# A change to a kernel

A Trainium2 kernel in raw Bass. Each change is traced through the code before it is run; then its result is given, and at the end why.

## The inputs

From the reference program:

~~~python
D_MODEL = 1024
BATCH = 1
SEQ = 512
DEPTH = 2
N_MIXERS = 2
N_HGRN_LAYERS = (DEPTH + 1) // 2
N_ATTN_LAYERS = DEPTH // 2
HGRN_EXPAND = 128
HGRN_HEADS = D_MODEL // HGRN_EXPAND
HGRN_KEY_DIM = HGRN_EXPAND
HGRN_VAL_DIM = D_MODEL // HGRN_HEADS
HGRN_QK_WIDTH = HGRN_HEADS * HGRN_KEY_DIM
HGRN_V_WIDTH = HGRN_HEADS * HGRN_VAL_DIM
HGRN_IN_WIDTH = 2 * HGRN_QK_WIDTH + 2 * HGRN_V_WIDTH
HGRN_CHUNK = 64
ATTN_HEAD_DIM = 128
DILATED_GROUPS = ((128, 1), (512, 4), (2048, 16))
HEADS_PER_GROUP = 4
N_GROUPS = len(DILATED_GROUPS)
ATTN_HEADS = HEADS_PER_GROUP * N_GROUPS
ATTN_WIDTH = ATTN_HEADS * ATTN_HEAD_DIM
ROPE_THETA = 10000.0
D_FF = ((8 * D_MODEL // 3 + 255) // 256) * 256
NORM_EPS = 1e-6
DEPTH_2 = 1
NSA_HEADS = 8
NSA_KV_GROUPS = 2
NSA_HPG = NSA_HEADS // NSA_KV_GROUPS
NSA_HEAD_DIM = 64
N_NSA_BRANCH = 3
CMP_LEN = 32
CMP_STRIDE = 16
CMP_HIDDEN = 128
SLC_LEN = 64
SLC_TOPK = 16
WINDOW = 512
Q_BLOCK = 128
FORCE_SCORE = 1.0e4
GLA_HEADS = 4
GLA_DK = 64
def setup_inputs(seed=0):
    out = dict(first_inputs(seed))
    for name, value in second_inputs(seed + 1).items():
        if name != "x":
            out[name + "_2"] = value
    return out
def setup_inputs(seed=0):
    import zlib
    import numpy as np
    out = dict(_drawn_inputs(seed))
    spreads = {}
    factors = {'hgrn_out_norm': 3.049,
     'norm_mix_2': 3.783,
     'cmp_pe_k_2': 8.0,
     'cmp_pe_v_2': 22.821,
     'gla_gate_b_2': 3.461,
     'gla_norm_2': 7.57,
     'norm_ffn_2': 12.243}
    for name, (base, spread) in spreads.items():
        noise = np.random.default_rng([zlib.crc32(name.encode()), seed]).standard_normal(out[name].shape)
        drawn = base * np.exp(spread * noise) if base else spread * noise
        out[name] = jnp.asarray(drawn.astype(out[name].dtype))
    for name, factor in factors.items():
        out[name] = (out[name] * factor).astype(out[name].dtype)
    return out
~~~

## The kernel

This version passes the check below. Parts that the changes do not touch are left out, as marked.

~~~python
import concourse.bass as bass
from concourse import mybir
from contextlib import ExitStack
F32 = mybir.dt.float32
R32 = mybir.dt.float32r
U32 = mybir.dt.uint32
ALU = mybir.AluOpType
ACT = mybir.ActivationFunctionType
AX = mybir.AxisListType
P = 128
T = 512
D = 1024
DC = D // P
TT = T // P
# ... lines 15 to 17 left out
C = 128
NCH = T // C
LEVELS = 7
# ... lines 21 to 26 left out
HD = 64
# ... lines 28 to 55 left out
SPLIT_AT = {unit: n for n, unit in enumerate(SPLIT)}
def split_use(section, k, i=None, per=0):
    n = SPLIT_AT[(section, k)]
    done = n + 1 if i is None else i * per + (n + 1)
    if n < 2:
        return n % 2, done, None
    last, lk = SPLIT[n - 2]
    free = FIRST[last] + lk + 1
    return n % 2, done, free if i is None else i * per + free
def ring_use(section, k, i=None, per=0):
    n = FIRST[section] + k
    count = 16 * (n // RING + 1)
    return n % RING, count if i is None else i * (16 * per // RING) + count
def program(nc, a, out):
    names = """x_loaded norm_consts consts_loaded w_hi w_lo u_tmp u_hi u_lo_even u_lo_odd g_full g_hi g_lo o_full o_hi o_lo
        m_full m_hi m_lo spilled reloaded nsa_consts w_used h_ready sq_ready sq_sum ms_ready rstd lb_steps
        sig_f sig_q sig_g vf_ready forget key query silu_g log_f cum dec_in dec_out chunk_decay
        x_ready vt_ps vt_ready kt_ps kt_ready score_ps scores st_ps states o_ps o_sq o_ms o_rstd o_scaled
        gate_norm up_norm gate_sig gate_silu stored credit
        av_ready raw_ready rope_cos rope_sin qk_ready sc_ps sc_masked sc_max sc_negmax p_exp p_logsum
        p_recip lse lse_diag p_norm pt_ps pt_ready lse_ps lse_rows ao_ps mix_max1 mix_max mix_diff mix_exp mix_sum1
        mix_sum mix_recip mix_weight ao_raw ao_ready
        nt_ready nrot_ps nrope_cos nrope_sin nrope ntm_ready ngate_ready gv_ready cmp_loaded kvpe_zero kvpe hid_ps
        hid_sig hid kc_ps kc_ready vc_ps vbd cs_ps cs_masked cs_max cs_sub cs_exp cs_sum cs_rec cs_gate cs_valid cs_w
        ct_ps ct_ready co_ps oa_ready ns_ps ns_masked ns_max ns_neg ns_exp nt_ps npt_ready no_ps n_rec n_w ns_scaled
        oa_acc gz_ps z_b z_abs z_exp z_ln z_min log_a gr_sig gr_silu gb_ready mg_sig mg_a
        merged""".split()
    with ExitStack() as ctx:
        def sb(name, *shape):
            return ctx.enter_context(nc.sbuf_tensor(name, [P, *shape], F32))
        s = {n: ctx.enter_context(nc.semaphore(n)) for n in names}
        w_ready = [ctx.enter_context(nc.semaphore(f"w_ready{r}")) for r in range(RING)]
        LINE = 1024
        base = (nc.sbuf_base + 31) // 32 * 32
        arena_at = (base + 511) // 512 * 512
        us_at = (arena_at + 4 * ARENA + LINE - 1) // LINE * LINE
        ctx.enter_context(nc.sbuf_tensor("below", [P, (arena_at - base) // 4], F32))
        arena = sb("arena", ARENA)
        ctx.enter_context(nc.sbuf_tensor("between", [P, (us_at - arena_at) // 4 - ARENA], F32))
        h = arena[:, H_AT:ARENA].rearrange("p (c t) -> p c t", c=DC)
        hid = nc.alloc_sbuf_tensor_at("hid", [P, 2, HC, T], R32, offset=arena_at)
        us = ctx.enter_context(nc.sbuf_tensor("u_split", [P, 2, DC, T], R32))
        ws = ctx.enter_context(nc.sbuf_tensor("w_split", [P, 2, 2, SLOT], R32))
        ring = sb("ring", RING, SLOT)
        rs = sb("rs_norm", T)
# ... lines 101 to 107 stand in the diff
        gbias, start = small[:, 4:6], small[:, 8:12]
        mixer_consts = sb("mixer_consts", 2 * T + 9 * P)
        cos_a = mixer_consts[:, P:P + T]
        sin_a = mixer_consts[:, P + T:P + 2 * T]
        win_mask = mixer_consts[:, P + 2 * T:P + 4 * T].rearrange("p (b n) -> p b n", b=TT)
        res_mask = sb("res_mask_sb", 2, P)
        rot_n, cos_n, sin_n = mixer_consts[:, 0:P], cos_a, sin_a
        at = P + 2 * T
        cmp_mask = mixer_consts[:, at:at + 2 * TT * NB].rearrange("p (k n) -> p k n", k=2)
        pos_kv = mixer_consts[:, at + 256:at + 320].rearrange("p (k n) -> p k n", k=2)
        gw2 = mixer_consts[:, at + 320:at + 576]
        ps = ctx.enter_context(nc.psum_tensor("ps", [P, 8, 512], F32))
        def views(used=0):
            at = [used]
            def take(*shape):
                n = 1
                for x in shape:
                    n *= x
                v = arena[:, at[0]:at[0] + n]
                at[0] += n
                assert at[0] <= ARENA, at[0]
                if len(shape) == 2:
                    v = v.rearrange("p (a b) -> p a b", a=shape[0])
                if len(shape) == 3:
                    v = v.rearrange("p (a b c) -> p a b c", a=shape[0], b=shape[1])
                return v
            return take
        take = views(used=2 * HC * T)
        sq_, sf_, sg_ = take(T), take(T), take(T)
        vf, fg, key0, qry0, lf = take(T), take(T), take(T), take(T), take(T)
        key = [key0, arena[:, 8 * T:9 * T]]
        qry = [qry0, arena[:, 9 * T:10 * T]]
        sgl, bcum = take(T), take(T)
        dec = take(LEVELS + 2, T)
        vT = take(NCH, C)
        kT = take(NCH, C)
        sc_mat = take(T)
        st = take(NCH, P)
        chd = take(NCH)
# ... lines 147 to 149 left out
        L_END, L_STATE = LEVELS, LEVELS + 1
# ... lines 151 to 200 left out
        KOFF = [0, 4 * P, 7 * P, 9 * P]
# ... lines 202 to 204 left out
        gdec = [take(LEVELS + 2, T) for _ in range(2)]
        gkT = take(2, 3 * P)
        gchd = take(2, NCH)
        gsc, gst = take(T), take(NCH, P)
        gsig = take(2, T)
        gsr = take(HEADS_G, T)
        GO_AT = (2 + 2 * (LEVELS + 2)) * T + 6 * P + 2 * NCH + T + NCH * P + 6 * T
# ... lines 212 to 216 left out
        def tokens(g, b):
            return slice(b * P, (b + 1) * P) if g == 0 else slice(b, T, RESIDUES)
# ... lines 219 to 221 left out
        constants = ((gains, "gains"), (ones, "ones"), (ident, "ident"), (lvl_mask, "lvl_mask"), (reset, "reset"),
                     (lbl, "lbl"), (hgain, "hgain"), (cos_a, "cos_a"), (sin_a, "sin_a"),
                     (win_mask, "win_mask"), (res_mask, "res_mask"),
                     (gbias, "gbias"), (ggain, "ggain"))
        ALL_CONSTANTS = 16 * (len(constants) - 2)
        @block.sync
        def _(sp):
            for c in range(DC):
                sp.dma_start(h[:, c], a["x"][:, c]).then_inc(s["x_loaded"], 16)
            for dst, name in constants[:2]:
                sp.dma_start(dst[:], a[name]).then_inc(s["norm_consts"], 16)
            for name, units, width in SECTIONS:
                w, n0 = a["w_" + name], FIRST[name]
                k0 = 0
                if n0 == 0:
                    for k in range(RING):
                        sp.dma_start(ring[:, k, 0:width], w[k]).then_inc(w_ready[k], 16)
                    for dst, const in constants[2:]:
                        sp.dma_start(dst[:], a[const]).then_inc(s["consts_loaded"], 16)
                    k0 = RING
                loops = (units - k0) // RING
                if loops > 1:
                    with sp.Fori(0, loops) as i:
                        for k in range(k0, k0 + RING):
                            r = (n0 + k) % RING
                            sp.wait_ge(s["w_used"], i * RING + (n0 + k - RING + 1))
                            sp.dma_start(ring[:, r, 0:width], w[bass.ds(i * RING + k, 1)].rearrange("a p n -> (a p) n")
                                         ).then_inc(w_ready[r], 16)
                    k0 += loops * RING
                for k in range(k0, units):
# ... lines 252 to 257 stand in the diff
            return head + n if isinstance(head, int) else (head[0], head[1] + n)
        def hgrn_unit(head, k):
            return ("hgrn", 4 * head + k) if isinstance(head, int) else ("hgrn", 4 * head[1] + k, head[0], 8)
        def over_heads(engine, body):
            with engine.Fori(0, (HEADS_H - 2) // 2) as i:
                body((i, 0))
                body((i, 1))
            body(HEADS_H - 2)
            body(HEADS_H - 1)
        H_CREDIT = 2
        def h_done(k, n):
            return 8 * k + n + 1 + H_CREDIT
        NORM_AFTER = [None, 0, 2, 3, 5, 6, 7, 9]
        NORM_INPUT = [0, 1, 2, 3, None, 4, 5, None]
        @block.tensor
        def _(pe):
            def plain(section, k, rhs, bank, i=None, per=0, first=True, last=True, n=8):
                r, v = ring_use(section, k, i, per)
                pe.wait_ge(w_ready[r], v)
                for c in range(n):
                    m = nc.tensor.matmul(ps[:, bank], ring[:, r, c * P:(c + 1) * P], rhs(c),
                                         start=first and c == 0, stop=last and c == n - 1)
                return m
            def unit(section, k, act, bank, i=None, per=0, n=8, ready=None):
                r, v, _ = split_use(section, k, i, per)
                pe.wait_ge(s["w_lo"], v)
                for c in range(n):
                    if ready is not None:
                        ready(c)
                    w = slice(c * P, (c + 1) * P)
                    nc.tensor.matmul(ps[:, bank], ws[:, 0, r, w], act[:, 0, c], start=c == 0, stop=False)
                    nc.tensor.matmul(ps[:, bank], ws[:, 0, r, w], act[:, 1, c], start=False, stop=False)
                    m = nc.tensor.matmul(ps[:, bank], ws[:, 1, r, w], act[:, 0, c], start=False, stop=c == n - 1)
# ... lines 291 to 309 left out
            def ffn(f, k_upd, m):
                for half in range(2):
                    gu, down, G = f"gu{f}{'ab'[half]}", f"down{f}{'ab'[half]}", HC * (2 * f + half)
                    def tile(j, i=None, ready=None):
                        at = G + j + 1 if i is None else i * 2 + (G + j + 1)
                        pe.wait_ge(s["g_full"], at)
                        if ready is not None:
                            pe.wait_ge(s["h_ready"], h_done(k_upd - 1, DC - 2))
                        used(unit(gu, 2 * j, us, 2 * (j % 2), i, 4, ready=ready))
                        if ready is not None:
                            mean_square((1, 3, 6)[f])
                            pe.wait_ge(s["h_ready"], h_done(k_upd - 1, DC - 1))
                        used(unit(gu, 2 * j + 1, us, 2 * (j % 2) + 1, i, 4))
                    tile(0, ready=None if half else u_chunk(m))
                    tile(1)
                    with pe.Fori(0, (HC - 3) // 2) as i:
                        tile(2, i)
                        tile(3, i)
                    tile(HC - 1)
                    def hid_chunk(c):
                        pe.wait_ge(s["g_lo"], G + c + 1)
                    with pe.Fori(0, DC // 4) as i:
                        for j in range(4):
                            pe.wait_ge(s["h_ready"], i * 4 + (8 * (k_upd + half) + j + 1))
                            used(unit(down, j, hid, 4 + j % 2, i, 4, n=HC, ready=hid_chunk if j == 0 else None))
            BANK = (1, 0, 2, 3)
            FREED = ("sig_f", "query", "silu_g", "vf_ready")
            def hgrn_project(head, k, ready=None):
                name, first, *loop = hgrn_unit(head, k)
                if head != 0:
# ... lines 340 to 354 stand in the diff
                    m = nc.tensor.matmul(ps[:, 6, c * C:(c + 1) * C], keys(c), values(c), start=True, stop=True)
                m.then_inc(s["st_ps"], 1)
            def chunk_outputs(head, it, values, sc, stv, dv, rows):
                pe.wait_ge(s["scores"], cnt(head, 8, 8))
                pe.wait_ge(s["states"], cnt(head, 3, 3))
                pe.wait_ge(s["x_ready"], cnt(it, 9, 9))
                for c in range(NCH):
                    t = slice(c * C, (c + 1) * C)
                    m = nc.tensor.matmul(ps[:, 7, t], values(c), sc[:, t], start=True, stop=c == 0)
                    if c:
                        m = nc.tensor.matmul(ps[:, 7, t], stv[rows, c], dv[rows, L_STATE, t], start=False, stop=True)
                m.then_inc(s["o_ps"], 1)
            def output_mean_square(head, sq):
                pe.wait_ge(s["o_sq"], cnt(head, 1, 1))
                nc.tensor.matmul(ps[:, 6], ones[:], sq, start=True, stop=True).then_inc(s["o_ms"], 1)
            ALL = slice(0, P)
            def hgrn_head(head):
                nxt, nxt2 = later(head, 1), later(head, 2)
                pe.wait_ge(s["vf_ready"], cnt(head, 1, 1))
                pe.wait_ge(s["o_rstd"], cnt(head, 2, 2))
                for c in range(NCH):
# ... lines 376 to 381 stand in the diff
                for c in range(NCH - 1):
                    m = nc.tensor.transpose(ps[:, 6, c * C:(c + 1) * C], dec[:, L_END, c * C:(c + 1) * C], ident[:])
                m.then_inc(s["kt_ps"], 1)
                if head != HEADS_H - 1:
                    hgrn_project(nxt, 2)
                pe.wait_ge(s["kt_ready"], cnt(head, 1, 1))
                chunk_states(lambda c: kT[:, c], lambda c: vT[:, c])
                if head != HEADS_H - 1:
                    hgrn_project(nxt, 3)
                chunk_outputs(head, head, lambda c: vT[:, c], sc_mat, st, dec, ALL)
                if not isinstance(head, int):
                    hgrn_project(nxt2, 0)
                output_mean_square(head, osq)
                if not isinstance(head, int):
                    hgrn_project(nxt2, 1)
            pe.wait_ge(s["norm_consts"], 32)
            mean_square(0)
            for k in range(4):
                hgrn_project(0, k, ready=None if k else u_chunk(0))
            for k in range(2):
                hgrn_project(1, k)
            pe.wait_ge(s["consts_loaded"], ALL_CONSTANTS)
            over_heads(pe, hgrn_head)
            project("hgrn_out", 0, hid, s["o_lo"], credit=1)
            ffn(0, 1, 1)
            def by_tokens(o, rr, per, width, c0, toks, first, last):
                for cc in range(per):
                    w = slice(cc * width, (cc + 1) * width)
                    uh, ul = us[:, 0, c0 + cc, toks], us[:, 1, c0 + cc, toks]
# ... lines 411 to 460 left out
            def attn_core(j):
                for g in range(GROUPS):
                    pe.wait_ge(s["p_norm"], 2 * j + 1 + (g > 0))
                    for b in range(TT):
                        for half in range(2 if g == 0 else 1):
                            m = nc.tensor.transpose(SC_BANKS[g][:, b, half * P:(half + 1) * P],
                                                    SC[g][:, b, half * P:(half + 1) * P], ident[:])
                    m.then_inc(s["pt_ps"], 1)
                for g in range(GROUPS):
                    hd = slice(j * P, (j + 1) * P)
# ... lines 471 to 484 left out
                for g, bank in enumerate((2, 3, 7)):
                    for b in range(TT):
                        m = nc.tensor.matmul(ps[:, bank, b * P:(b + 1) * P], ones[:], dgl[:, g * TT + b],
# ... lines 488 to 550 left out
            for x in range(2):
                pe.wait_ge(s["kvpe"], 8 * (x + 1))
                pe.wait_ge(s["nt_ready"], 12 + x)
                bank = 1 - x
                for l in range(16):
                    m = nc.tensor.matmul(ps[:, bank, 0:2 * NB], w1[:, x, l], kvp[:, x, l], start=l == 0, stop=l == 15)
# ... lines 557 to 571 left out
            for tt in range(TT):
                for hh in range(HEADS_N):
                    rows = slice(hh // 4 * HD, hh // 4 * HD + HD)
                    m = nc.tensor.matmul(cs[:, hh // 4, tt, hh % 4], qraw[rows, hh % 4, tt * P:(tt + 1) * P], kc[rows],
# ... lines 576 to 579 left out
            for b in range(2):
                for k in range(4):
                    tt, g = divmod(b * 4 + k, 2)
                    m = nc.tensor.transpose(ps[:, 6 + b, k * P:(k + 1) * P],
                                            sC[:, tt, 4 * g:4 * g + 4].rearrange("p h n -> p (h n)"), ident[:])
# ... lines 585 to 593 left out
            def nsa_scores(e):
                hh, x = divmod(e, 2)
                rows = slice(hh // 4 * HD, hh // 4 * HD + HD)
# ... lines 597 to 603 left out
                for tt in range(TT):
                    m = nc.tensor.matmul(base[:, BOFF[tt]:BOFF[tt] + (tt + 1) * P], qrot[rows, hh % 4, tt * P:(tt + 1) * P],
                                         kr[rows, x, 0:(tt + 1) * P], start=True, stop=True)
                m.then_inc(s["ns_ps"], 1)
            def nsa_transposes(e):
                base = ps[:, 3 * (e % 2):3 * (e % 2) + 3].rearrange("p a n -> p (a n)")
                for tt in range(TT):
                    pe.wait_ge(s["ns_scaled"], 4 * e + tt + 1)
                    for k in range(tt + 1):
                        at = KOFF[k] + (tt - k) * P
                        m = nc.tensor.transpose(base[:, at:at + P], prob[:, e % 2, OFF[tt] + k * P:OFF[tt] + (k + 1) * P],
                                                ident[:])
                m.then_inc(s["nt_ps"], 1)
            def nsa_values(e):
# ... lines 618 to 621 left out
                vcols = slice(x * P + hh // 4 * HD, x * P + hh // 4 * HD + HD)
                rows = slice(hh % 2 * HD, hh % 2 * HD + HD)
                for k in range(TT):
                    m = nc.tensor.matmul(ps[rows, 6 + hh % 2, k * P:T], vsw[:, k, vcols],
# ... lines 626 to 641 left out
            for hh in range(HEADS_G):
                p, I = hh // 2, HEADS_H + hh
                rows = slice(hh % 2 * HD, hh % 2 * HD + HD)
                dv = gdec[p]
                vals = lambda c: vG[:, c, hh * P:(hh + 1) * P]
                chunk_scores(I, HEADS_H + p, dv, kg[:, p], qg[:, p], rows, first_x=hh % 2 == 0)
                if hh % 2 == 0:
                    if hh:
                        pe.wait_ge(s["o_rstd"], 2 * I + 2)
                    pe.wait_ge(s["x_ready"], 9 * (HEADS_H + p) + 8)
                    for c in range(NCH - 1):
                        m = nc.tensor.transpose(ps[:, 6, c * C:(c + 1) * C], dv[:, L_END, c * C:(c + 1) * C], ident[:])
# ... lines 654 to 662 left out
                chunk_outputs(I, HEADS_H + p, vals, gsc, gst, dv, rows)
# ... lines 664 to 686 left out
        def _(act):
            def hi(section, k, i=None, per=0):
# ... lines 689 to 691 left out
                if free is not None:
# ... lines 693 to 695 left out
            def norm(n, nxt=None):
# ... lines 697 to 708 left out
                if m is None:
# ... lines 710 to 735 left out
            def ffn(f, nxt):
                for half in range(2):
                    gu, down, G = f"gu{f}{'ab'[half]}", f"down{f}{'ab'[half]}", HC * (2 * f + half)
                    def tile(j, i=None):
                        x = j % 2
                        at = lambda v, per: v if i is None else i * per + v
                        last = j == HC - 1
                        hi(down, 0) if last else hi(gu, 2 * j + 2, i, 4)
                        act.wait_ge(s["gate_norm"], at(G + j + 1, 2))
                        nc.scalar.activation(sgate[:, x], gnorm[:, x], ACT.Sigmoid).then_inc(s["gate_sig"], 1)
                        hi(down, 1) if last else hi(gu, 2 * j + 3, i, 4)
                        act.wait_ge(s["g_full"], at(G + j + 3, 2))
                        dst = hid[:, 0, j] if i is None else hid[:, 0, bass.ds(i * 2 + j, 1)].rearrange("p a t -> p (a t)")
# ... lines 749 to 758 left out
            def decay_exps(it, dv, part):
                lo, hi, ready = ((5, 7, 2), (3, 5, 4), (0, 3, 7), (7, 8, 8))[part]
                act.wait_ge(s["dec_in"], cnt(it, 8, ready))
                nc.scalar.activation(dv[:, lo:hi], dv[:, lo:hi], ACT.Exp).then_inc(s["dec_out"], 1)
            def state_exps(it, cum, dv, ends):
                act.wait_ge(s["cum"], cnt(it, 1, 1))
                nc.scalar.activation(dv[:, L_STATE], cum, ACT.Exp).then_inc(s["dec_out"], 1)
                act.wait_ge(s["dec_out"], cnt(it, 5, 5))
                nc.scalar.copy(ends, dv[:, L_STATE, C - 1::C]).then_inc(s["chunk_decay"], 1)
# ... lines 768 to 777 left out
            def hgrn_sigmoid(head, k, dst, done):
                src = (1, 0, 2)[k]
                act.wait_ge(s["w_used"], cnt(head, 4, FIRST["hgrn"] + k + 1))
                if head != 0 and k:
                    act.wait_ge(s[("", "query", "silu_g")[k]], cnt(later(head, -1), 1, 1))
                nc.scalar.activation(dst, ps[:, src], ACT.Sigmoid).then_inc(s[done], 1)
# ... lines 784 to 807 left out
            def hgrn_head(head):
# ... lines 809 to 814 left out
                nc.scalar.copy(vT, ps[:, 6].rearrange("p (c t) -> p c t", c=NCH)).then_inc(s["vt_ready"], 1)
# ... lines 816 to 820 left out
                nc.scalar.copy(kT[:, 0:3], ps[:, 6, 0:3 * C].rearrange("p (c t) -> p c t", c=3)).then_inc(s["kt_ready"], 1)
# ... lines 822 to 865 left out
            for j in range(HPG):
# ... lines 867 to 896 left out
                for g, bank in enumerate((2, 3, 7)):
                    act.wait_ge(s["lse_ps"], 3 * j + g + 1)
                    dst = lrow[:, g].rearrange("p (b m) -> p b m", b=TT if g == 0 else P)
                    nc.scalar.copy(dst, natural(g, ps[:, bank])).then_inc(s["lse_rows"], 1)
# ... lines 901 to 954 left out
            for g in range(2):
                for k in range(4):
                    rows = slice(32 * k, 32 * k + 32)
                    nc.scalar.copy(vbd[rows, g, k * HD:(k + 1) * HD], ps[rows, 7, g * HD:(g + 1) * HD]).then_inc(s["vbd"], 1)
# ... lines 959 to 1010 left out
            for hh in range(HEADS_G):
                if hh % 2 == 0:
                    act.wait_ge(s["kt_ps"], HEADS_H + hh // 2 + 1)
                    nc.scalar.copy(gkT[:, hh // 2], ps[:, 6, 0:3 * C]).then_inc(s["kt_ready"], 1)
# ... lines 1015 to 1038 left out
        def _(pool):
            def lo(section, k, i=None, per=0):
                slot, done, _ = split_use(section, k, i, per)
                r, _ = ring_use(section, k)
                w = WIDTH[section]
                pool.wait_ge(s["w_hi"], done)
# ... lines 1045 to 1066 left out
            def ffn(f):
                for half in range(2):
                    gu, down, G = f"gu{f}{'ab'[half]}", f"down{f}{'ab'[half]}", HC * (2 * f + half)
                    def tile(j, i=None):
                        for k in range(2):
                            lo(down, k) if j == HC - 1 else lo(gu, 2 * j + 2 + k, i, 4)
                        pool.wait_ge(s["g_hi"], G + j + 1 if i is None else i * 2 + (G + j + 1))
                        dst, src = ((hid[:, 1, j], hid[:, 0, j]) if i is None else
# ... lines 1075 to 1085 left out
            def decayed(it, dv, k_, q_, operands=(), between={}):
                for sem, v in operands:
                    pool.wait_ge(sem, v)
                for n, l in enumerate((6, 5, 4, 3, 2, 1, 0, L_END, L_STATE)):
                    if n in between:
                        between[n]()
                    if n in (0, 2, 4, 7, 8):
                        pool.wait_ge(s["dec_out"], cnt(it, 5, {0: 1, 2: 2, 4: 3, 7: 4, 8: 5}[n]))
                    if n >= 7:
                        if n == 8:
                            pool.wait_ge(s["chunk_decay"], cnt(it, 1, 1))
                        nc.gpsimd.tensor_tensor(dv[:, l], dv[:, l], (k_, q_)[n - 7], ALU.mult).then_inc(s["x_ready"], 1)
                        continue
                    m = 1 << l
                    x = dv[:, l].rearrange("p (b h m) -> p b h m", h=2, m=m)
                    kk = k_.rearrange("p (b h m) -> p b h m", h=2, m=m)
                    qq = q_.rearrange("p (b h m) -> p b h m", h=2, m=m)
                    nc.gpsimd.tensor_tensor(x[:, :, 0], x[:, :, 0], kk[:, :, 0], ALU.mult)
                    nc.gpsimd.tensor_tensor(x[:, :, 1], x[:, :, 1], qq[:, :, 1], ALU.mult).then_inc(s["x_ready"], 1)
            def hgrn_decayed(head, between):
                x = (head if isinstance(head, int) else head[1]) % 2
                decayed(head, dec, key[x], qry[x], ((s["query"], cnt(head, 1, 1)), (s["key"], cnt(head, 1, 1))), between)
# ... lines 1108 to 1145 left out
            for j in range(HPG):
# ... lines 1147 to 1155 left out
                nc.gpsimd.tensor_tensor(dgl, ident[:, None, :].broadcast_to((P, GROUPS * TT, P)),
                                        lsev.rearrange("p g b -> p (g b)")[:, :, None].broadcast_to((P, GROUPS * TT, P)),
# ... lines 1158 to 1196 left out
        def _(dve):
            def norm(n, done=None):
# ... lines 1199 to 1204 left out
                for c in range(DC):
                    if m is not None and c >= 4:
                        dve.wait_ge(s["u_lo_odd"] if c % 2 else s["u_lo_even"], 4 * m + (c - 4) // 2 + 1)
                    nc.vector.scalar_tensor_tensor(out=h[:, c] if m is None else utmp[:, c % 4], in0=h[:, c],
                                                   scalar=gains[:, n, c:c + 1], in1=rs[:], op0=ALU.mult, op1=ALU.mult
                                                   ).then_inc(done if m is None else s["u_tmp"], 1)
                    if m is not None and c % 2 == 0 and c:
                        odd_lo(c - 1)
                    if m is None and n == 4 and c >= 2:
                        add_square(5, c - 1)
                if m is not None:
# ... lines 1216 to 1240 left out
            def residual(section, base, norm=None):
                loops = DC if norm is None else DC // 2
# ... lines 1243 to 1252 left out
            def ffn(f, norm):
                for half in range(2):
                    gu, down, G = f"gu{f}{'ab'[half]}", f"down{f}{'ab'[half]}", HC * (2 * f + half)
                    def tile(j, i=None, first=False):
                        x = j % 2
                        at = lambda v, per: v if i is None else i * per + v
                        if first and j == 0:
                            dve.wait_ge(s["rstd"], 2 * (1, 3, 6)[f] + 2)
                        dve.wait_ge(s["w_used"], at(FIRST[gu] + 2 * j + 1, 4))
                        nc.vector.tensor_tensor(gnorm[:, x], ps[:, 2 * x], rs[:], ALU.mult).then_inc(s["gate_norm"], 1)
                        dve.wait_ge(s["gate_sig"], at(G + j + 1, 2))
                        nc.vector.tensor_tensor(sgate[:, x], sgate[:, x], gnorm[:, x], ALU.mult).then_inc(s["gate_silu"], 1)
                        dve.wait_ge(s["w_used"], at(FIRST[gu] + 2 * j + 2, 4))
                        if not first:
                            dve.wait_ge(s["g_lo"], at(G + j - 1, 2))
                        nc.vector.tensor_tensor(gtmp[:, x], ps[:, 2 * x + 1], rs[:], ALU.mult).then_inc(s["up_norm"], 1)
                        dve.wait_ge(s["gate_silu"], at(G + j + 1, 2))
                        dve.wait_ge(s["up_norm"], at(G + j + 1, 2))
# ... lines 1271 to 1276 left out
                    tile(HC - 1)
                    residual(down, 4, norm if half else None)
            nc.vector.memset(eps[:], EPS).then_inc(s["credit"], 1)
            nc.vector.memset(chd, 0.0).then_inc(s["credit"], 1)
            nc.vector.memset(start[:, 0:1], 0.0).then_inc(s["g_full"], 2)
            nc.vector.memset(start[:, 1:2], 0.0).then_inc(s["h_ready"], 2)
            nc.vector.memset(start[:, 3:4], 0.0).then_inc(s["merged"], 2)
            nc.vector.memset(lbt[:, 7, 0:1], 0.0).then_inc(s["o_lo"], 1)
            nc.vector.memset(start[:, 2:3], 0.0).then_inc(s["o_rstd"], 2)
            for c in range(1, DC - 1):
                add_square(0, c)
            dve.wait_ge(s["norm_consts"], 32)
            def cumulate(it, b, log_decay):
                nc.vector.tensor_tensor_scan(b, reset[:], log_decay, 0.0, ALU.mult, ALU.add).then_inc(s["cum"], 1)
                dve.wait_ge(s["cum"], cnt(it, 1, 1))
            def level_exponents(b, dv, l):
                m = 1 << l
                bb = b.rearrange("p (b h m) -> p b h m", h=2, m=m)
                x = dv[:, l].rearrange("p (b h m) -> p b h m", h=2, m=m)
                ref = bb[:, :, 0, m - 1:m].broadcast_to((P, T // (2 * m), m))
                nc.vector.tensor_tensor(x[:, :, 0], ref, bb[:, :, 0], ALU.subtract)
                nc.vector.tensor_tensor(x[:, :, 1], bb[:, :, 1], ref, ALU.subtract).then_inc(s["dec_in"], 1)
            def end_exponents(b, dv):
                b2 = b.rearrange("p (c t) -> p c t", c=NCH)
                nc.vector.tensor_tensor(dv[:, L_END].rearrange("p (c t) -> p c t", c=NCH),
                                        b2[:, :, C - 1:C].broadcast_to((P, NCH, C)), b2, ALU.subtract
                                        ).then_inc(s["dec_in"], 1)
            def exponents(it, b, log_decay, dv):
                cumulate(it, b, log_decay)
                for l in range(LEVELS - 1, -1, -1):
# ... lines 1307 to 1324 stand in the diff
                nc.vector.tensor_copy(stv[:, 1], ps[:, 6, 0:C]).then_inc(s["states"], 1)
                for c in (1, 2):
                    dve.wait_ge(s["states"], cnt(head, 3, c))
                    dve.wait_ge(s["chunk_decay"], cnt(it, 1, 1))
                    nc.vector.scalar_tensor_tensor(out=stv[:, c + 1], in0=stv[:, c], scalar=ends[:, c:c + 1],
                                                   in1=ps[:, 6, c * C:(c + 1) * C], op0=ALU.mult, op1=ALU.add
                                                   ).then_inc(s["states"], 1)
            def head_output(head, gain, r, tmp, gate, dst, done):
                dve.wait_ge(s["o_rstd"], cnt(head, 2, 4))
                nc.vector.scalar_tensor_tensor(out=tmp, in0=ps[:, 7], scalar=gain[:, 0:1], in1=r,
                                               op0=ALU.mult, op1=ALU.mult).then_inc(s["o_scaled"], 1)
                dve.wait_ge(s["o_scaled"], cnt(head, 1, 1))
                nc.vector.tensor_tensor(dst, tmp, gate, ALU.mult).then_inc(done, 1)
            norm(0)
            dve.wait_ge(s["consts_loaded"], ALL_CONSTANTS)
            lbs = s["lb_steps"]
            nc.vector.tensor_tensor(lbt[:, 3], lbl[:, 0], lbl[:, 1], ALU.max).then_inc(lbs, 1)
            dve.wait_ge(lbs, 1)
            nc.vector.tensor_tensor(lbt[:, 3], lbt[:, 3], lbl[:, 2], ALU.max).then_inc(lbs, 1)
            dve.wait_ge(lbs, 2)
            for r in range(3):
                nc.vector.tensor_tensor(lbt[:, r], lbl[:, r], lbt[:, 3], ALU.subtract).then_inc(lbs, 1)
            dve.wait_ge(lbs, 6)
            nc.vector.tensor_tensor(lbt[:, 3], lbt[:, 0], lbt[:, 1], ALU.add).then_inc(lbs, 1)
            dve.wait_ge(lbs, 7)
            nc.vector.tensor_tensor(lbt[:, 3], lbt[:, 3], lbt[:, 2], ALU.add).then_inc(lbs, 1)
            dve.wait_ge(lbs, 8)
            nc.vector.reciprocal(lbt[:, 4], lbt[:, 3]).then_inc(lbs, 1)
            dve.wait_ge(lbs, 9)
            nc.vector.tensor_tensor(lb, lbt[:, 0], lbt[:, 4], ALU.mult).then_inc(lbs, 1)
            dve.wait_ge(lbs, 10)
            nc.vector.tensor_scalar(omlb, lb, -1.0, 1.0, ALU.mult, ALU.add).then_inc(lbs, 1)
            dve.wait_ge(lbs, 11)
            def hgrn_gates(head):
                x = (head if isinstance(head, int) else head[1]) % 2
                col = bass.ds(head[0] * 2 + head[1], 1) if not isinstance(head, int) else slice(head, head + 1)
# ... lines 1361 to 1363 left out
                nc.vector.tensor_scalar(key[x], fg, -1.0, 1.0, ALU.mult, ALU.add).then_inc(s["key"], 1)
                dve.wait_ge(s["sig_q"], cnt(head, 1, 1))
                nc.vector.tensor_tensor(qry[x], sq_, ps[:, 0], ALU.mult).then_inc(s["query"], 1)
# ... lines 1367 to 1398 left out
            def rope(N):
                dve.wait_ge(s["raw_ready"], N + 1)
                for lower in (0, 64):
                    src, dst = slice(lower, lower + 64), slice(64 - lower, 128 - lower)
# ... lines 1403 to 1408 left out
            def mix_max(j):
# ... lines 1410 to 1414 left out
                nc.vector.tensor_tensor(lrow, lrow, mxw[:, None, :].broadcast_to((P, GROUPS, T)), ALU.subtract
                                        ).then_inc(s["mix_diff"], 1)
            def mix_apply(j):
# ... lines 1418 to 1424 left out
                nc.vector.tensor_tensor(lrow, lrow, rec[:, None, :].broadcast_to((P, GROUPS, T)), ALU.mult
# ... lines 1426 to 1434 left out
            for j in range(HPG):
# ... lines 1436 to 1439 left out
                for g in range(GROUPS):
# ... lines 1441 to 1445 left out
                    else:
                        nc.vector.scalar_tensor_tensor(out=SC[g], in0=SC_BANKS[g], scalar=float(P) ** -0.5,
                                                       in1=res_mask[:, g - 1:g].broadcast_to((P, TT, P)),
# ... lines 1449 to 1458 left out
                nc.vector.tensor_tensor(SC[0], SC[0], lrec[:, 0, :, None].broadcast_to((P, TT, 2 * P)), ALU.mult
# ... lines 1460 to 1462 left out
                nc.vector.tensor_tensor(both, both, r12.broadcast_to((P, 2 * TT, P)), ALU.mult).then_inc(s["p_norm"], 1)
# ... lines 1464 to 1494 left out
            for x in range(2):
                dve.wait_ge(s["nt_ready"], 5 + x)
                for g in range(2):
                    src = slice(g * HD, (g + 1) * HD)
                    kv = kvraw[src, x].rearrange("p (n l o) -> p o l n", l=8, o=2)
                    pos = pos_kv[src, x].rearrange("p (l o) -> p o l", o=2)
                    for odd in range(2):
                        for hi in range(2):
                            dst = kvp[odd * HD:(odd + 1) * HD, x, 8 * hi:8 * hi + 8, g * NB:g * NB + 31]
                            nc.vector.tensor_tensor(dst, kv[:, odd, :, hi:hi + 31],
                                                    pos[:, odd, 8 * hi:8 * hi + 8, None].broadcast_to((HD, 8, 31)),
# ... lines 1506 to 1508 left out
            for x in range(2):
# ... lines 1510 to 1512 left out
                else:
                    for g in range(2):
                        src = slice(g * NB, (g + 1) * NB)
                        m = nc.vector.tensor_tensor(hidv[:, g * P:(g + 1) * P].rearrange("p (k n) -> p k n", k=4),
                                                    hsig[:, 1, None, src].broadcast_to((P, 4, NB)),
                                                    ps[:, 0, src][:, None, :].broadcast_to((P, 4, NB)), ALU.mult)
# ... lines 1519 to 1531 left out
            mk = cmp_mask[:].rearrange("p k (t n) -> p k t n", t=TT)
            dve.wait_ge(s["cs_ps"], 1)
            for g in range(2):
                nc.vector.tensor_tensor(sC[:, :, 4 * g:4 * g + 4], cs[:, g], mk[:, 0, :, None, :].broadcast_to((P, TT, 4, NB)),
# ... lines 1536 to 1539 left out
            nc.vector.tensor_tensor(sC, sC, cmx[:, :, :, None].broadcast_to(SH), ALU.subtract).then_inc(s["cs_sub"], 1)
# ... lines 1541 to 1544 left out
            nc.vector.tensor_tensor(sC, sC, mk[:, 1, :, None, :].broadcast_to(SH), ALU.mult).then_inc(s["cs_valid"], 1)
# ... lines 1546 to 1551 left out
            nc.vector.tensor_tensor(sC, sC, cw[:, :, :, None].broadcast_to(SH), ALU.mult).then_inc(s["cs_w"], 1)
# ... lines 1553 to 1575 left out
            def nsa_add(i, odd):
                dve.wait_ge(s["no_ps"], i * 4 + (2 * odd + 2))
                rows = slice(odd * HD, odd * HD + HD)
                o = oaT[rows, i] if isinstance(i, int) else oaT[rows, bass.ds(i, 1)].rearrange("p a t -> p (a t)")
                nc.vector.tensor_tensor(o, o, ps[rows, 6 + odd], ALU.add).then_inc(s["oa_acc"], 1)
# ... lines 1581 to 1632 left out
def kernel(**inputs):
# ... lines 1634 to 1641 left out
        return np.ascontiguousarray(w.reshape(HC, P, DC, P).transpose(2, 1, 0, 3).reshape(DC, P, HC * P))
    def cols(v):
        return v.reshape(-1, P).T
    arrays = {"x": np.ascontiguousarray(g["x"][0].reshape(T, DC, P).transpose(2, 1, 0))}
    w = fm(g["hgrn_w_in"][0]).reshape(4, 8, P, D)
    arrays["w_hgrn"] = np.ascontiguousarray(w[[1, 0, 3, 2]].transpose(1, 0, 2, 3).reshape(32, P, D))
    arrays["w_hgrn_out"] = fm(g["hgrn_w_out"][0])
    ffns = [(g["ffn_w_in"][n][:, :FF], g["ffn_w_in"][n][:, FF:], g["ffn_w_down"][n]) for n in range(2)]
    ffns.append((g["w_ffn_gate_2"][0], g["w_ffn_up_2"][0], g["w_ffn_down_2"][0]))
    for n, (gate, up, w_down) in enumerate(ffns):
        both = np.stack([fm(gate), fm(up)], 1).reshape(2, 2 * HC, P, D)
        for half in range(2):
            arrays[f"w_gu{n}{'ab'[half]}"] = np.ascontiguousarray(both[half])
            arrays[f"w_down{n}{'ab'[half]}"] = down(w_down[half * HC * P:(half + 1) * HC * P])
    def tm(w):
        return np.ascontiguousarray(w.reshape(4, 2, P, -1).transpose(0, 2, 1, 3).reshape(4, P, -1))
    AW = GROUPS * HPG * P
    qkv = g["attn_w_qkv"][0]
    arrays["w_attn_v"] = np.concatenate([tm(qkv[:, 2 * AW + n * 512:2 * AW + (n + 1) * 512]) for n in range(GROUPS)])
    w = fm(qkv[:, :2 * AW]).reshape(2, GROUPS, HPG, P, D)
    arrays["w_attn_qk"] = np.ascontiguousarray(w.transpose(2, 1, 0, 3, 4).reshape(24, P, D))
    w = fm(g["attn_w_out"][0]).reshape(2, 4, P, GROUPS, 2, 2, P)
    arrays["w_attn_out"] = np.ascontiguousarray(w.transpose(0, 4, 1, 2, 5, 3, 6).reshape(2 * DC, P, 6 * P))
    arrays["gains"] = np.ascontiguousarray(np.stack([cols(v) for v in (
        g["norm_mix"][0], g["norm_ffn"][0], g["norm_mix"][1], g["norm_ffn"][1], g["final_norm"],
        g["norm_mix_2"][0], g["norm_ffn_2"][0], g["norm_final_2"])], 1))
    arrays["lbl"] = np.ascontiguousarray(g["hgrn_lb_logits"].reshape(3, DC, P).transpose(2, 0, 1))
    arrays["hgain"] = np.ascontiguousarray(g["hgrn_out_norm"].reshape(P, 1))
    arrays["ident"] = np.eye(P, dtype=np.float32)
# ... lines 1671 to 1677 stand in the diff
    cuts = np.cumsum([0, HEADS_N * HD, 12 * HD, 3 * HEADS_N, HEADS_G * HD, HEADS_G * HD, HEADS_G * P, RANK,
                      HEADS_G * P, 2 * D])
    wq, wkv, wgate, wgq, wgk, wgv, wlr, wr, wmerge = [w[:, lo:hi] for lo, hi in zip(cuts[:-1], cuts[1:])]
    wq = wq.reshape(D, 2, 4, HD).transpose(0, 2, 1, 3).reshape(D, 512)
    kv = [wkv[:, n * P:(n + 1) * P] for n in range(6)]
    arrays["w_nsa_fm"] = fm(np.concatenate([wq, kv[0], kv[1], kv[2], kv[4]], 1))
    w = np.concatenate([kv[3], kv[5], wgate], 1)
    arrays["w_nsa_tm"] = np.ascontiguousarray(w.reshape(2, 4, P, TM_COLS).transpose(0, 2, 1, 3).reshape(2, P, -1))
    arrays["w_gla_v"] = tm(wgv)
    arrays["w_gla_fm"] = fm(np.concatenate([wgq, wgk], 1))
    arrays["w_gla_lr"] = fm(np.concatenate([wlr, np.zeros((D, P - RANK), np.float32)], 1))
    arrays["w_gla_r"] = fm(wr)
    up = np.concatenate([g["w_up_nsa_2"][0], g["w_up_gla_2"][0]], 0)
    arrays["w_merge"] = np.ascontiguousarray(
        np.stack([fm(wmerge[:, :D]), fm(wmerge[:, D:]), fm(up)], 1).reshape(3 * DC, P, D))
    arrays["w_mix_out"] = fm(g["w_out_2"][0])
    arrays["cmp_w1"] = np.ascontiguousarray(np.stack(
        [g[n][0].reshape(16, P, P).transpose(1, 0, 2) for n in ("cmp_k_w1_2", "cmp_v_w1_2")], 1))
    zero = np.zeros((P, HD), np.float32)
    arrays["cmp_w2k"] = np.ascontiguousarray(np.concatenate([zero, g["cmp_k_w2_2"][0], zero], 1))
    arrays["cmp_w2v"] = np.ascontiguousarray(g["cmp_v_w2_2"][0])
    arrays["pos_kv"] = np.ascontiguousarray(np.stack(
        [np.concatenate([g[n][0].T] * 2) for n in ("cmp_pe_k_2", "cmp_pe_v_2")], 1))
    arrays["gw2"] = np.ascontiguousarray(g["gla_gate_w2_2"][0])
    arrays["gbias"] = np.ascontiguousarray(g["gla_gate_b_2"][0].reshape(2, P).T)
    arrays["ggain"] = np.ascontiguousarray(g["gla_norm_2"].reshape(P, 1))
    half = 8
    rot = np.zeros((P, P), np.float32)
    for base in (0, HD):
# ... lines 1707 to 1709 left out
    inv = (np.float32(500000.0) ** (-np.arange(half, dtype=np.float32) / np.float32(half))).astype(np.float32)
    ang = (np.arange(T, dtype=np.float32)[None, :] * inv[:, None]).astype(np.float32)
# ... lines 1712 to 1714 left out
    blk = np.arange(NB)
    seen = (blk * 16 + 31 <= np.arange(T)[:, None]) & (blk < NB - 1)
    seen = seen.reshape(TT, P, NB).transpose(1, 0, 2).reshape(P, TT * NB)
    arrays["cmp_mask"] = np.ascontiguousarray(np.stack([np.where(seen, 0.0, NEG), seen], 1).astype(np.float32))
    inv = (1.0 / (np.float32(10000.0) ** (np.arange(0, P, 2, dtype=np.float32) / np.float32(P)))).astype(np.float32)
    ang = (np.arange(T, dtype=np.float32)[None, :] * inv[:, None]).astype(np.float32)
    arrays["cos_a"] = np.concatenate([np.cos(ang)] * 2).astype(np.float32)
    arrays["sin_a"] = np.concatenate([np.sin(ang), -np.sin(ang)]).astype(np.float32)
    cur, prev = si >= ti, si <= ti
# ... lines 1724 to 1727 left out
    arrays["res_mask"] = np.ascontiguousarray(
        np.where(np.stack([cur, cur & (si % 4 == ti % 4)], 1), 0.0, NEG).astype(np.float32))
# ... lines 1730 to 1737 left out
~~~

## The check

Each version is built for the chip and then run in the instruction-level simulator with its race detector on. The run must end, and the outputs must be finite and agree with the reference within bounds. A version can fail by a data race, a semaphore race, a deadlock, NaN or inf, wrong values, a read of memory that it has not written, or a refusal by the build. The simulator fills memory that was never written with NaN and refuses most reads of bytes that still belong to an earlier tile. The race detector takes semaphore waits and drains, with what follows from them, as order. Queue order serves between TensorE's matmuls and transposes, except in the row-tile case below; on another engine it does not order a compute instruction's write after an earlier compute instruction's read, whatever the distance. It also counts as data races, when nothing orders them, two engines on one PSUM bank and 32-partition quadrant, reads included; two matmuls from different row tiles of one tiling mode into one bank and quadrant; and two Pool instructions in which different Q7 cores both read or both write the same 16 partitions, the cores being counted from each operand's start partition. A wait on an engine's compute instruction covers its earlier compute instructions. Most reads of SBUF or PSUM bytes last written under another tensor's name are refused, padding included.

## Change 1, to the kernel above

~~~diff
--- before.py
+++ after.py
@@ -101,7 +101,7 @@
         gains = sb("gains_sb", NORMS, DC)
         ident = sb("ident_sb", P)
         ones = sb("ones_sb", P)
-        lvl_mask = sb("lvl_mask_sb", LEVELS + 1, P)
+        lvl_mask = sb("lvl_mask_sb", LEVELS, P // 2)
         reset = sb("reset_sb", T)
         small = sb("small", 16)
         hgain, ggain, eps, waited = [small[:, n:n + 1] for n in range(4)]
@@ -252,6 +252,7 @@
                     r = (n0 + k) % RING
                     sp.wait_ge(s["w_used"], n0 + k - RING + 1)
                     sp.dma_start(ring[:, r, 0:width], w[k]).then_inc(w_ready[r], 16)
+        LEVEL_AT = [(4, 0)] + [(5 - n // 2 % 2, n % 2 * T // 2) for n in range(LEVELS)]
         def cnt(head, per, n):
             return per * head + n if isinstance(head, int) else head[0] * (2 * per) + (per * head[1] + n)
         def later(head, n):
@@ -340,15 +341,21 @@
                     pe.wait_ge(s[FREED[k]], cnt(later(head, -1), 1, 1))
                 used(unit(name, first, us, BANK[k], *loop, ready=ready))
             def chunk_scores(head, it, dv, k_, q_, rows, first_x=True):
-                for n, l in enumerate(list(range(LEVELS - 1, -1, -1)) + [None]):
-                    if l is not None and first_x:
-                        pe.wait_ge(s["x_ready"], cnt(it, 9, n + 1))
-                    if n >= 2:
-                        pe.wait_ge(s["scores"], cnt(head, 8, n - 1))
+                for c in range(NCH):
+                    t = slice(c * C, (c + 1) * C)
+                    m = nc.tensor.matmul(ps[:, 4, t], k_[rows, t], q_[rows, t], start=True, stop=True)
+                m.then_inc(s["score_ps"], 1)
+                for n, l in enumerate(range(LEVELS - 1, -1, -1), 1):
+                    if first_x:
+                        pe.wait_ge(s["x_ready"], cnt(it, 9, n))
+                    if n >= 3:
+                        pe.wait_ge(s["scores"], cnt(head, 8, max(n - 3, 1)))
+                    bank, at = LEVEL_AT[n]
                     for c in range(NCH):
                         t = slice(c * C, (c + 1) * C)
-                        kk, qq = (k_[rows, t], q_[rows, t]) if l is None else (dv[rows, l, t], dv[rows, l, t])
-                        m = nc.tensor.matmul(ps[:, 4 + n % 2, t], kk, qq, start=True, stop=True)
+                        later_half = dv[rows, l, t].rearrange("p (b h m) -> p b h m", h=2, m=1 << l)[:, :, 1]
+                        m = nc.tensor.matmul(ps[:, bank, at + c * C // 2:at + (c + 1) * C // 2], dv[rows, l, t], later_half,
+                                             start=True, stop=True)
                     m.then_inc(s["score_ps"], 1)
             def chunk_states(keys, values):
                 for c in range(NCH - 1):
@@ -376,6 +383,8 @@
                     m = nc.tensor.transpose(ps[:, 6, c * C:(c + 1) * C], vf[:, c * C:(c + 1) * C], ident[:])
                 m.then_inc(s["vt_ps"], 1)
                 x = (head if isinstance(head, int) else head[1]) % 2
+                pe.wait_ge(s["key"], cnt(head, 1, 1))
+                pe.wait_ge(s["query"], cnt(head, 1, 1))
                 chunk_scores(head, head, dec, key[x], qry[x], ALL)
                 pe.wait_ge(s["vt_ready"], cnt(head, 1, 1))
                 pe.wait_ge(s["x_ready"], cnt(head, 9, 8))
@@ -1307,18 +1316,20 @@
                     level_exponents(b, dv, l)
                 end_exponents(b, dv)
             def gather_scores(head, sc, after=lambda n: None):
-                for n, l in enumerate(list(range(LEVELS - 1, -1, -1)) + [LEVELS]):
+                dve.wait_ge(s["score_ps"], cnt(head, 8, 1))
+                nc.vector.tensor_tensor(sc.rearrange("p (c t) -> p c t", c=NCH), ps[:, 4].rearrange("p (c t) -> p c t", c=NCH),
+                                        ident[:, None, :].broadcast_to((P, NCH, P)), ALU.mult).then_inc(s["scores"], 1)
+                after(0)
+                for n, l in enumerate(range(LEVELS - 1, -1, -1), 1):
                     dve.wait_ge(s["score_ps"], cnt(head, 8, n + 1))
-                    if n:
-                        dve.wait_ge(s["scores"], cnt(head, 8, n))
-                    mk = lvl_mask[:, l:l + 1].broadcast_to((P, NCH, P))
-                    sv = sc.rearrange("p (c t) -> p c t", c=NCH)
-                    pv = ps[:, 4 + n % 2].rearrange("p (c t) -> p c t", c=NCH)
-                    if n == 0:
-                        nc.vector.tensor_tensor(sv, pv, mk, ALU.mult).then_inc(s["scores"], 1)
-                    else:
-                        nc.vector.memset(waited[:], 0.0)
-                        nc.vector.copy_predicated(sv, mk.bitcast(U32), pv).then_inc(s["scores"], 1)
+                    dve.wait_ge(s["scores"], cnt(head, 8, n))
+                    mm = 1 << l
+                    bank, at = LEVEL_AT[n]
+                    pv = ps[:, bank, at:at + T // 2].rearrange("p (c b m) -> p c b m", c=NCH, m=mm)
+                    sv = sc.rearrange("p (c b h m) -> p c b h m", c=NCH, h=2, m=mm)[:, :, :, 1]
+                    mk = lvl_mask[:, l].rearrange("p (b m) -> p b m", m=mm)[:, None].broadcast_to((P, NCH, P // 2 // mm, mm))
+                    nc.vector.memset(waited[:], 0.0)
+                    nc.vector.copy_predicated(sv, mk.bitcast(U32), pv).then_inc(s["scores"], 1)
                     after(n)
             def chain_states(head, it, stv, ends):
                 dve.wait_ge(s["st_ps"], cnt(head, 1, 1))
@@ -1671,7 +1682,8 @@
     arrays["ones"] = np.ones((P, P), np.float32)
     si, ti = np.arange(P)[:, None], np.arange(P)[None, :]
     masks = [(si // (2 << l) == ti // (2 << l)) & (si // (1 << l) % 2 == 0) & (ti // (1 << l) % 2 == 1)
-             for l in range(LEVELS)] + [si == ti]
+             for l in range(LEVELS)]
+    masks = [m[:, np.arange(P) // (1 << l) % 2 == 1] for l, m in enumerate(masks)]
     arrays["lvl_mask"] = np.ascontiguousarray(np.stack(masks, 1).astype(np.float32))
     arrays["reset"] = np.ascontiguousarray(np.broadcast_to((np.arange(T) % C != 0).astype(np.float32), (P, T)))
     w = g["w_in_2"][0]
~~~

### Trace

1. The hunks, in order.
 - `lvl_mask` in SBUF shrinks from `LEVELS + 1, P` to `LEVELS, P // 2`, that is [128, 7, 64].
 - `LEVEL_AT` is new: a (bank, column) pair for each of the eight score products, over PSUM banks 4 and 5.
 - `chunk_scores` (TensorE): the diagonal product goes first, into bank 4. Seven half-width products follow, with moved waits on `x_ready` and `scores` and the same eight increments of `score_ps`.
 - `hgrn_head` (TensorE): new waits on `key` and `query`.
 - `gather_scores` (VectorE): the diagonal is multiplied by `ident` into `sc`, then seven `copy_predicated` write the later halves, with eight increments of `scores`.
 - Host: `masks` loses the diagonal and keeps only later-half columns.

2. Mask shape and space. Each mask keeps the 64 columns with `np.arange(P) // (1 << l) % 2 == 1`, and seven are stacked on axis 1, giving (128, 7, 64). That equals the SBUF tensor, so the DMA covers every byte that is read. The tensor shrinks from 4096 to 1792 bytes per partition, so space closes.

3. Table by hand. The comprehension has its own n from 0 to 6, so product n uses entry n-1 of it. Product 0 is (4, 0), full width. Products 1 and 2 are (5, 0) and (5, 256); 3 and 4 are (4, 0) and (4, 256); 5 and 6 are (5, 0) and (5, 256); 7 is (4, 0). In chunk c a product writes columns `at + 64c` to `at + 64c + 64`; the last end is 256 + 256 = 512, inside one 2 KiB bank.

4. Are the values right? For l = 6, `later_half` is [rows, 1, 64], tokens 64..127 of the chunk. For l = 0 it is [rows, 64, 1], the odd tokens. The stationary operand is still all 128 tokens, so the output is [s, later t], ordered as (b m). The gather reads `p (c b m)` from PSUM and writes `p (c b h m)` at h = 1, which puts column b·m+j at token b·2m+m+j. The mask has the same compact order. Product 0 times `ident` fills all of `sc` with the diagonal and zeros, provided the scores are finite. The values agree with the old gather.

5. Are the operands legal? `mk` is [P, 4, 64/m, m] with step 0 on c; `sv` and `pv` have the same shape. The unchanged `sC` operation already has three free dims and a broadcast. The PSUM operand is one tensor input; the mask and destination are in SBUF. The matmul reads SBUF and writes fp32 PSUM, 64 columns per instruction. Its moving operand has two free dims against one on the output, each with 64 elements; nothing printed contradicts that.

6. Counts. TensorE increments `score_ps` once plus seven times, eight per head, and VectorE increments `scores` eight times. `cnt(head, 8, n + 1)` for n = 7 is 8 per head, and `chunk_outputs` waits for `cnt(head, 8, 8)`. Product 3 waits for `scores` 1, which needs `score_ps` 1, already issued. No cycle shows.

7. Is the whole bank free before each product overwrites it? The waits are `if n >= 3: pe.wait_ge(s["scores"], cnt(head, 8, max(n - 3, 1)))`: product 3 waits for 1, 4 for 1, 5 for 2, 6 for 3, 7 for 4. By address:
 - 3 overwrites (4, 0) and 4 overwrites (4, 256), both held by product 0: gather 0 gives 1. Ordered.
 - 5 overwrites product 1: gather 1 gives 2. Ordered.
 - 6 overwrites product 2: gather 2 gives 3. Ordered.
 - 7 overwrites product 3: gather 3 gives 4. Ordered.
 So no byte is overwritten too early.

8. By bank the answer differs. The Trainium skill's page on PSUM says that TensorE writing and VectorE reading one bank × quadrant at the same time collide even at disjoint columns, and that the guard goes by bank × quadrant, not by address. Head 0 of the GLA part, I = 8: VectorE starts gather 1 after `score_ps` reaches 64 + 2 and `scores` 64 + 1. It reads bank 5, columns 0..255. Product 2 writes bank 5, columns 256..511, and since n = 2 has no `scores` wait, only `x_ready` stands before it. Gather 1 asks for product 1 only, not product 2. Does either wait imply the other side has finished? Not in the printed lines: the `x_ready` increment for level 5 comes from GpSimd multiplies that wait on `dec_out`, and `dec_out` follows `dec_in` and `cum`, none of which depends on this gather.

9. Can `x_ready` or the callbacks hide it? The GLA odd heads pass `first_x=hh % 2 == 0`, which is false, so not even `x_ready` is awaited. Products 1 and 2 are issued back to back. Gather 1 becomes eligible at product 1's increment (and gather 0's), while product 2 may still be writing bank 5. The `after` and `between` bodies for the HGRN heads are left out, but they cannot supply a TensorE wait in the GLA odd heads. The pair is unordered.

10. The other pairs. Product 4 waits for `scores` 1 and writes bank 4 while gather 3 reads bank 4. Product 5 waits for `scores` 2 and writes bank 5 while gather 2 (the third gather) may still be reading bank 5. Product 6 waits for 3, gathers 1 and 2 done, but product 5's own gather reads bank 5 and is unordered with it. Product 7 waits for 4 and writes bank 4 while gather 4 reads it. The old code alternated banks with a wait on `n - 1`, which freed the whole bank, so these conflicts are new.

11. Head boundary. Product 0 of the next head writes bank 4, last read by gather 7. `chunk_outputs` of the earlier head waits for all eight `scores`, and TensorE runs its matmuls in program order. That wait also separates the row tiles of the GLA even and odd heads, since the gathers had waited on all of the earlier products. Writes to `sc` by gather 0 follow `score_ps`, which follows the earlier head's `chunk_outputs` in TensorE order. This place closes.

12. First read of the keys. In HGRN the new `key` and `query` waits cover product 0. In GLA product 0 reads `kg` and `qg` before the `x_ready` wait that used to precede it; the lines that may wait for them are left out, so this stays open.

13. The PSUM bank sharing in steps 8 to 10 ranks first: in every HGRN and GLA head, TensorE writes one half of a bank while VectorE reads the other, with no printed ordering, and in the odd GLA heads nothing could supply one. The GLA key read is a possible second race. Values, counts and shapes close. The forecast is a data race by PSUM bank conflict, most likely on bank 5 between product 2 and gather 1 of an early head.

Verdict before the run: it fails with a data race (chance of passing: 4 in 100).

### Result

The version failed with a data race.

~~~text
PsumBankConflict: PSUM bank conflict (core 0): DVE READ(ps) and the earlier PE WRITE(ps) both use PSUM bank 5, partitions 0-31, and nothing orders them: the earlier instruction is PE instruction #162 and engine DVE is only synchronized with PE instructions through #158.
Prior Instruction I-1280 :  PE Matmult out=[dt.float32@ps_set+3008:[[4096, 128], [1, 64]]] in=[dt.float32@arena_set+19360:[[28736, 128], [64, 2], [1, 32]], dt.float32@arena_set+19328:[[28736, 128], [1, 128]]] start_tensor_calc=True stop_tensor_calc=True tile_size=(128, 128) tile_position=(0, 0)  update:S[score_ps]++1
Current Instruction I-11398 : DVE CopyPredicated out=[dt.float32@arena_set+22080:[[28736, 128], [128, 4], [1, 64]]] in=[dt.uint32@lvl_mask_sb_set+384:[[448, 128], [0, 4], [1, 64]], dt.float32@ps_set+2560:[[4096, 128], [1, 256]]]  update:S[scores]++1
~~~

## Trying a fix

Step 8 found it: PE #162 ends product 2 at bank 5, column 448; gather 1 reads from +2560, synchronized through #158. Step 10's pairs share this slip. Each gather must await its bank's last product, each pair's rewrite both gathers; step 12's GLA read needs `x_ready`.

~~~diff
--- before.py
+++ after.py
@@ -349,6 +349,6 @@
                     if first_x:
                         pe.wait_ge(s["x_ready"], cnt(it, 9, n))
-                    if n >= 3:
-                        pe.wait_ge(s["scores"], cnt(head, 8, max(n - 3, 1)))
+                    if n >= 3 and n % 2:
+                        pe.wait_ge(s["scores"], cnt(head, 8, n - 2))
                     bank, at = LEVEL_AT[n]
                     for c in range(NCH):
@@ -654,4 +654,6 @@
                 dv = gdec[p]
                 vals = lambda c: vG[:, c, hh * P:(hh + 1) * P]
+                if hh % 2 == 0:
+                    pe.wait_ge(s["x_ready"], 9 * (HEADS_H + p) + 1)
                 chunk_scores(I, HEADS_H + p, dv, kg[:, p], qg[:, p], rows, first_x=hh % 2 == 0)
                 if hh % 2 == 0:
@@ -1317,10 +1319,10 @@
                 end_exponents(b, dv)
             def gather_scores(head, sc, after=lambda n: None):
-                dve.wait_ge(s["score_ps"], cnt(head, 8, 1))
+                dve.wait_ge(s["score_ps"], cnt(head, 8, 2))
                 nc.vector.tensor_tensor(sc.rearrange("p (c t) -> p c t", c=NCH), ps[:, 4].rearrange("p (c t) -> p c t", c=NCH),
                                         ident[:, None, :].broadcast_to((P, NCH, P)), ALU.mult).then_inc(s["scores"], 1)
                 after(0)
                 for n, l in enumerate(range(LEVELS - 1, -1, -1), 1):
-                    dve.wait_ge(s["score_ps"], cnt(head, 8, n + 1))
+                    dve.wait_ge(s["score_ps"], cnt(head, 8, min(n + 2, 8)))
                     dve.wait_ge(s["scores"], cnt(head, 8, n))
                     mm = 1 << l
~~~

Products 3, 5 and 7 wait for `scores` 1, 3 and 5, so each bank's gathers are finished. Gather n waits for `score_ps` n + 2, at most 8, so its bank is fully written and the `after` callbacks again follow the same levels as before the change. Totals stay eight. Product 5 needs gather 2, which needs only product 3, so no cycle shows. The left-out callbacks and GLA lines remain the risk, a modest one. Chance of passing: 85 in 100.

The patched version passed the check.

The pass confirms that the combined waits order both banks; the patched version was not run on a chip. Only gathers 1, 3 and 5 and products 5 and 7 needed stronger waits for bank sharing; gather 7 has its bank's only product left and still waits for 8. The banks do not need the even gathers' added counts. Those counts put `after(n)` behind product n + 1, the same level that it followed in the original; whether that order is needed rests on the left-out `after` bodies, and the trace did not check it. "step 12's GLA read needs `x_ready`" is unproven: step 12 says "this stays open", and no run tested that hunk alone.

## Why change 1 failed

The rule is bank × quadrant, not address; the check and the Trainium skill's PSUM page give it. The original kernel alternated `4 + n % 2` and waited for `cnt(head, 8, n - 1)`, so a bank was rewritten only after its previous gather. A chip would be harmed if the accesses overlapped: the page measured collisions at disjoint columns, with error 1004 and mostly wrong reads.

The trace in hindsight. Step 8 decided it. It traced the pair in a GLA head; the reported operands span 128 partitions, so that instance uses full rows as in `hgrn_head`, which step 13 also covers. Step 9's "The pair is unordered" and step 13's "nothing could supply one" rest on left-out lines, since the GLA gather calls and their `after`, where VectorE could wait, are not printed. The pairs in step 10 recount correctly, but the message shows none of them, only the bank 5 pair of product 2 and gather 1. The `kg`/`qg` doubt of step 12 is not settled: the patched version adds an `x_ready` wait there, and no run shows that it was needed.

To carry over. When several products share a PSUM bank, check that any two accesses by different engines to one bank and quadrant are ordered, in either direction, whatever columns they touch; freeing only the overwritten columns is not enough.
